# A change to a kernel

A Trainium2 kernel in Tile. Each change is traced through the code before it is run; then its result is given, and at the end why.

## The reference

~~~python
import numpy as np
def setup_inputs():
    batch, seq_len, d_model = (16, 2048, 256)
    return {'w': np.random.randn(d_model).astype(np.float32) * 0.1, 'u': np.random.randn(d_model).astype(np.float32), 'k': np.random.randn(batch, seq_len, d_model).astype(np.float32), 'v': np.random.randn(batch, seq_len, d_model).astype(np.float32)}
def reference(w: np.ndarray, u: np.ndarray, k: np.ndarray, v: np.ndarray) -> np.ndarray:
    batch, seq_len, d_model = k.shape
    output = np.zeros_like(v)
    for b in range(batch):
        aa = np.zeros(d_model, dtype=np.float32)
        bb = np.zeros(d_model, dtype=np.float32)
        pp = np.full(d_model, -1e+38, dtype=np.float32)
        for t in range(seq_len):
            kk = k[b, t, :].copy()
            vv = v[b, t, :].copy()
            ww = u + kk
            qq = np.maximum(pp, ww)
            e1 = np.exp(pp - qq)
            e2 = np.exp(ww - qq)
            output[b, t, :] = (e1 * aa + e2 * vv) / (e1 * bb + e2 + 1e-08)
            ww = pp - w + kk
            qq = np.maximum(ww, kk)
            e1 = np.exp(ww - qq)
            e2 = np.exp(kk - qq)
            aa = e1 * aa + e2 * vv
            bb = e1 * bb + e2
            pp = qq
    return output.astype(np.float32)
import numpy as _np_drawn
_drawn = setup_inputs
def setup_inputs():
    _np_drawn.random.seed(64133007)
    return _drawn()
~~~

## The kernel

This version passes the check below.

~~~python
from contextlib import ExitStack
import concourse.bass as bass
import concourse.tile as tile
from concourse import bass_utils, mybir
from concourse._compat import with_exitstack
F32 = mybir.dt.float32
F32R = mybir.dt.float32r
BF16 = mybir.dt.bfloat16
ALU = mybir.AluOpType
ACT = mybir.ActivationFunctionType
@with_exitstack
def kernel_body(
    ctx: ExitStack,
    tc: tile.TileContext,
    w: bass.AP,
    u: bass.AP,
    k: bass.AP,
    v: bass.AP,
    out: bass.AP,
):
    nc = tc.nc
    pinned = {}
    def K(ins):
        block, e, new = nc.cur_bb.bb, ins.ins.engine, []
        for i in reversed(block.instructions):
            if i.engine == e:
                new.append(i)
                if i.name == pinned.get(e):
                    break
        for a, b in zip(new[1:], new):
            tc.add_manual_dep(b, a.name, mybir.DependencyInfo(
                mybir.DependencyClass.NoSync, mybir.DependencyReason.DATA), reason="order")
        pinned[e] = new[0].name
        return ins
    PE, DVE, SC, POOL, SP = nc.tensor, nc.vector, nc.scalar, nc.gpsimd, nc.sync
    B, T, Dm = k.shape
    HS = 63
    TC = 2 * HS
    T0 = T % TC
    NST = T // TC
    D = 2 * Dm
    GB = T0
    NG = 3
    NH = NG * GB
    AHEAD = 4
    LAG = 10
    HALVES = 8
    RS = 2.0 ** -43
    LNRS = 43 * 0.6931471805599453
    CAP = 68.0
    NEAR = 44.0
    consts = ctx.enter_context(tc.tile_pool(name="consts", bufs=1))
    kpool = ctx.enter_context(tc.tile_pool(name="kpool", bufs=AHEAD))
    vpool = ctx.enter_context(tc.tile_pool(name="vpool", bufs=AHEAD))
    vbpool = ctx.enter_context(tc.tile_pool(name="vbpool", bufs=2))
    ezpool = ctx.enter_context(tc.tile_pool(name="ezpool", bufs=7))
    rpool = ctx.enter_context(tc.tile_pool(name="rpool", bufs=5))
    small = ctx.enter_context(tc.tile_pool(name="small", bufs=2))
    tiny = ctx.enter_context(tc.tile_pool(name="tiny", bufs=1))
    psd = ctx.enter_context(tc.tile_pool(name="psd", bufs=1, space=bass.MemoryType.PSUM))
    psn = ctx.enter_context(tc.tile_pool(name="psn", bufs=1, space=bass.MemoryType.PSUM))
    pst = ctx.enter_context(tc.tile_pool(name="pst", bufs=1, space=bass.MemoryType.PSUM))
    first_phase = ctx.enter_context(ExitStack())
    def log_banks(name):
        first_phase.close()
        return first_phase.enter_context(tc.tile_pool(name=name, bufs=1, space=bass.MemoryType.PSUM))
    psx = [log_banks("psh")]
    pairs = []
    for c in range(NST):
        for p in range(4):
            if (c, p) == (0, 2):
                pairs += [(-1, 0), (-1, 1)]
            pairs.append((c, p))
    NP = len(pairs)
    kr_of, vr_of = {}, {}
    def is_head(n):
        return pairs[n][0] < 0
    def tiles_of(n):
        return 1 if pairs[n] == (-1, 1) else 2
    def head_view(x, g):
        b = 6 * g
        e = min(b + 6, B)
        return e - b, x[b:e, 0:T0, :].rearrange("n t d -> t n d")
    def load(n):
        kr = kpool.tile([128, 4, Dm], F32, tag="kr", name="kr")
        vr = vpool.tile([128, 4, Dm], F32, tag="vr", name="vr")
        kr_of[n], vr_of[n] = kr, vr
        c, p = pairs[n]
        if is_head(n):
            if p == 1:
                K(POOL.memset(kr[64:96, 0:2, :], 0.0))
                K(POOL.memset(vr[64:96, 0:2, :], 0.0))
            for t, x in ((kr, k), (vr, v)):
                for g in range(NG):
                    b = 6 * g + 4 * p
                    e = min(b + 2 * tiles_of(n), B)
                    if b < e:
                        K(SP.dma_start(out=t[g * GB:(g + 1) * GB, 0:e - b, :],
                                        in_=x[b:e, 0:T0, :].rearrange("n t d -> t n d")))
        else:
            t0 = T0 + c * TC
            r = min(128, T - t0)
            for t, x, eng in ((kr, k, SP if n <= AHEAD else POOL), (vr, v, SP)):
                K(eng.dma_start(
                    out=t[0:r, :, :], in_=x[4 * p:4 * p + 4, t0:t0 + r, :].rearrange("n t d -> t n d")))
    crow = consts.tile([128, Dm], F32, tag="crow", name="crow")
    K(DVE.memset(crow[96:128, :], 0.0))
    for r, x in ((96, w), (97, u)):
        K(SC.dma_start(out=crow[r:r + 31:30, :], in_=bass.AP(
            tensor=x.tensor, offset=x.offset, ap=[[0, 2], list(x.ap[0])])))
    def row_of(a, b):
        return crow[a:b, :].unsqueeze(1).broadcast_to([b - a, 4, Dm])
    for n in range(2):
        load(n)
    K(SC.preload_act_table_set("natural_log_exp_and_others"))
    def matrix(name, dt, width=128):
        return consts.tile([128, width], dt, tag=name, name=name)
    GE, NE = ALU.is_ge, ALU.not_equal
    def select(ap, cmp, fill, base, cm, n, step):
        K(POOL.affine_select(out=ap, in_=ap, pattern=[[step, n]], compare_op=cmp,
                             fill=fill, base=base, channel_multiplier=cm))
    def fill(ap, value):
        K(DVE.memset(ap.bitcast(F32) if ap.dtype == F32R else ap, value))
    M1, I1, IO, IOh = [matrix(x, F32) for x in ("M1", "I1", "IO", "IOh")]
    cc = matrix("cc", F32, 8)
    K(POOL.memset(cc, 0.0))
    def unit(j, r):
        select(cc[:, j:j + 1], NE, 1.0, r, -1, 1, 0)
    unit(2, TC)
    unit(3, TC + 1)
    K(POOL.memset(M1, -1.0))
    select(M1, GE, 0.0, -1, -1, 128, 1)
    K(POOL.iota(IO[:, 0:TC], pattern=[[0, 2], [1, HS]], base=0, channel_multiplier=0,
                allow_small_or_imprecise_dtypes=True))
    K(POOL.memset(I1, 0.0))
    select(I1, NE, 1.0, 0, -1, 128, 1)
    K(POOL.memset(cc[:, 4:5], 0.5))
    K(POOL.memset(cc[:, 5:6], CAP - LNRS))
    select(cc[:, 4:5], GE, 0.0, -HS, 1, 1, 0)
    select(cc[:, 4:5], GE, 0.0, TC - 1, -1, 1, 0)
    def head_blocks(f):
        fill(f[0:GB, GB:NH], 0.0)
        fill(f[GB:2 * GB, 2 * GB:NH], 0.0)
    NLE, NLZ, NLEh, NLZh = [matrix(x, F32R) for x in ("NLE", "NLZ", "NLEh", "NLZh")]
    def step_matrices(E, Z, rows, N, io):
        cw, cu = cc[:, rows:rows + 1], cc[:, rows + 1:rows + 2]
        K(DVE.scalar_tensor_tensor(E[:, 0:N], io[:, 0:N], cw, M1[:, 0:N], ALU.mult, ALU.add))
        K(DVE.scalar_tensor_tensor(Z[:, 0:N], I1[:, 0:N], cu, E[:, 0:N], ALU.add, ALU.add))
        K(DVE.tensor_scalar(E[:, 0:N], E[:, 0:N], cw, None, ALU.add))
    for f in (NLE, NLZ):
        fill(f[:, TC:128], 0.0)
    step_matrices(NLE, NLZ, 2, TC, IO)
    for f in (NLE, NLZ):
        fill(f[0:HS, HS:TC], 0.0)
    K(DVE.tensor_single_scalar(NLE[96:128, TC:128], cc[96:128, 2:3].broadcast_to([32, 2]),
                               -0.5 * HS, op=ALU.mult))
    fill(NLE[0:HS, TC:TC + 1], 0.5)
    K(DVE.scalar_tensor_tensor(NLE[:, TC + 1:128], cc[:, 2:3], -0.5 * HS, cc[:, 4:5], ALU.mult, ALU.add))
    for n in range(2, AHEAD):
        load(n)
    kms = [consts.tile([128, 4, Dm], F32R, tag=f"km{j}", name=f"km{j}") for j in range(2)]
    for t in kms:
        K(SC.activation(t[96:128, :, :], row_of(96, 128), ACT.Copy))
    kmh = [rpool.tile([128, 2, D], F32, tag="rd", name="kmh").rearrange(
        "p i (n d) -> p (i n) d", n=2).bitcast(F32R) for j in range(2)]
    OHE, OHV, OHhE, OHhV = [matrix(x, BF16, 56) for x in ("OHE", "OHV", "OHhE", "OHhV")]
    def matrices_for_sums():
        for t, x in ((OHE, 8), (OHV, 24)):
            fill(t, 0.0)
            fill(t[0:HS, x:x + 1], 1.0)
            K(DVE.tensor_single_scalar(t[:, x + 8:x + 9], cc[:, 4:5], 2.0, op=ALU.mult))
        K(DVE.tensor_copy(OHE[:, 40:49:8], cc[:, 2:4]))
    def patterns_for_head():
        unit(0, NH)
        unit(1, NH + 1)
        K(POOL.iota(IOh[:, 0:NH], pattern=[[0, NG], [1, GB]], base=0, channel_multiplier=0,
                    allow_small_or_imprecise_dtypes=True))
        K(POOL.memset(OHhE, 0.0))
        K(POOL.memset(OHhV, 0.0))
        for g in range(NG):
            K(POOL.memset(OHhE[g * GB:(g + 1) * GB, 8 + 3 * g:9 + 3 * g], 1.0))
            K(POOL.memset(OHhV[g * GB:(g + 1) * GB, 24 + 3 * g:25 + 3 * g], 1.0))
            select(OHhE[:, 40 + 3 * g:41 + 3 * g], NE, 1.0, NH + g, -1, 1, 0)
    def matrices_for_head():
        step_matrices(NLEh, NLZh, 0, NH, IOh)
        for f in (NLEh, NLZh):
            head_blocks(f)
            fill(f[:, NH:128], 0.0)
        for g in range(NG):
            fill(NLEh[g * GB:(g + 1) * GB, NH + g:NH + g + 1], 0.5)
        K(DVE.tensor_single_scalar(NLEh[96:98, NH:NH + NG], cc[96:98, 0:1].broadcast_to([2, NG]),
                                   -0.5 * GB, op=ALU.mult))
    Id, IdN, Lh, LhN, Lf, LfN = [matrix(x, BF16) for x in ("Id", "IdN", "Lh", "LhN", "Lf", "LfN")]
    def matrices_for_outputs():
        K(DVE.tensor_copy(Id, I1))
        K(DVE.tensor_single_scalar(IdN, I1, RS, op=ALU.mult))
        for t, s in ((Lh, 1.0), (LhN, RS)):
            K(DVE.tensor_single_scalar(t, M1, -s, op=ALU.mult))
            head_blocks(t)
            fill(t[:, NH:128], 0.0)
    def more_matrices_for_outputs():
        Lx = matrix("Lx", F32)
        K(DVE.tensor_scalar(Lx, M1, -1.0, None, ALU.mult))
        fill(Lx[0:HS, HS:TC], 0.0)
        K(DVE.tensor_scalar(Lx[:, 0:HS], Lx[:, 0:HS], cc[:, 2:3], None, ALU.add))
        K(DVE.tensor_scalar(Lx[:, HS:TC], Lx[:, HS:TC], cc[:, 3:4], None, ALU.add))
        fill(Lx[:, TC:128], 0.0)
        K(DVE.tensor_copy(Lf, Lx))
        K(DVE.tensor_single_scalar(LfN, Lx, RS, op=ALU.mult))
    EZ, X_of, KM = {}, {}, {}
    def round_k(n):
        r = NH if is_head(n) else TC
        i = 2 * tiles_of(n)
        if is_head(n):
            KM[n] = kmh.pop(0)
        else:
            KM[n] = kms[n % 2]
        K(DVE.tensor_copy(KM[n][0:r, 0:i, :], kr_of.pop(n)[0:r, 0:i, :]))
    def logs(n):
        kr = NH + 2 if is_head(n) else 128
        if n == HALVES:
            psx[0] = log_banks("psx")
        if n < HALVES:
            X = [psx[0].tile([128, 2, D], F32, tag=f"X{q}", name=f"X{q}") for q in range(2)]
        else:
            t = psx[0].tile([128, 2, 2, D], F32, tag="X", name="X")
            X = [t[:, 0], t[:, 1], t]
        km = KM.pop(n).rearrange("p (i n) d -> p i (n d)", i=2)
        for q, m in enumerate((NLEh, NLZh) if is_head(n) else (NLE, NLZ)):
            for i in range(tiles_of(n)):
                K(PE.matmul(X[q][:, i, :], m[0:kr, :], km[0:kr, i, :], start=True, stop=True))
        X_of[n] = X
    def ez_of(n):
        j = 2 * (n % 2)
        return EZ[n // 2][:, :, j:j + tiles_of(n), :]
    def exps(n):
        if n % 2 == 0:
            EZ[n // 2] = ezpool.tile([128, 4, 4, D], BF16, tag="ez", name="ez")
        i = tiles_of(n)
        X = X_of.pop(n)
        if n < HALVES:
            for q in range(2):
                K(SC.activation(ez_of(n)[:, 2 * q], X[q][:, 0:i, :], ACT.Exp))
        else:
            K(SC.activation(ez_of(n)[:, 0:4:2], X[2][:, :, 0:i, :], ACT.Exp))
    VB = {}
    def cast_v(n):
        r = NH if is_head(n) else TC
        i = 2 * tiles_of(n)
        vb = vbpool.tile([128, 4, Dm], BF16, tag="vb", name="vb")
        K(DVE.tensor_copy(vb[0:r, 0:i, :], vr_of.pop(n)[0:r, 0:i, :]))
        VB[n] = vb
    def times_v(n):
        ez = ez_of(n)
        i = tiles_of(n)
        r = NH if is_head(n) else TC
        vb = VB.pop(n).rearrange("p (i n) d -> p i (n d)", i=2)
        K(DVE.tensor_mul(ez[0:r, 1:4:2], ez[0:r, 0:4:2],
                         vb[0:r, 0:i, :].unsqueeze(1).broadcast_to([r, 2, i, D])))
    TOT, SUMS = {}, {}
    def step_of(n):
        return pairs[n][0]
    def group_of(c, j):
        return 2 * j if c == 0 else 1 + 2 * c + j
    first_of, last_of = {}, {}
    for n, (c, p) in enumerate(pairs):
        first_of.setdefault(c, n)
        last_of[c] = n
    def sums(n):
        c = step_of(n)
        head = c < 0
        if n == first_of[c]:
            TOT[c] = psn.tile([128, D], F32, tag="num", name="num")[0:48] if head else pst.tile(
                [48, D], F32, tag="tot", name="tot")
        for i in range(tiles_of(n)):
            for q in range(2):
                x = 2 * pairs[n][1] + i
                m = ((OHE, OHV), (OHhE, OHhV))[head][q][:, 8 - x:56 - x]
                r = (NH + NG if head else 128) if q == 0 else (NH if head else TC)
                K(PE.matmul(TOT[c], m[0:r, :], ez_of(n)[0:r, q, i, :],
                            start=n == first_of[c] and i == 0 and q == 0,
                            stop=n == last_of[c] and i == tiles_of(n) - 1 and q == 1,
                            skip_group_check=True))
    st, AB = {}, {}
    def copy_sums(c):
        ts = small.tile([48, D], F32, tag="ts", name="ts")
        K(SC.activation(ts, TOT.pop(c), ACT.Copy))
        st[c, "ts"] = ts
    def turn_sums(c):
        ts = st.pop((c, "ts"))
        tt = bank("num", [128, D]) if wide else bank("den", [128, 2, D])[:, 0]
        for d in range(4):
            K(PE.matmul(tt[:, 48 * d:48 * d + 48], ts[:, 128 * d:128 * d + 128], I1[0:48, 0:48],
                        start=d == 0, stop=d == 3, skip_group_check=True))
        st[c, "tt"] = tt
    def split_sums(c):
        tt = st.pop((c, "tt"))[:, 0:192].rearrange("p (k r) -> p r k", k=4)
        t = small.tile([128, 6, 32], F32, tag="tsum", name="tsum")
        K(DVE.tensor_copy(t.rearrange("p r (b k) -> p (r b) k", k=4), tt))
        st[c, "t"] = t
    S = consts.tile([128, 2 * NST + 1, 32], F32, tag="S", name="S")
    def state_logs(c):
        if c < 0:
            K(SC.activation(S[:, 0], st[c, "t"][:, 4], ACT.Ln))
            return
        lf = tiny.tile([128, 2, 32], F32, tag="lf", name="lf")
        K(SC.activation(lf, st[c, "t"][:, 4:6], ACT.Ln))
        st[c, "lf"] = lf
    def state_offsets(c):
        lf = st.pop((c, "lf"))
        for h in range(2):
            i = 2 * c + h
            K(DVE.scalar_tensor_tensor(S[:, i + 1], S[:, i], 0.0, lf[:, h], ALU.max, ALU.add))
        near = tiny.tile([128, 3, 32], F32, tag="near", name="near")
        K(DVE.tensor_scalar(near, S[:, 2 * c:2 * c + 3], NEAR, -NEAR, ALU.min, ALU.max))
        st[c, "near"] = near
    def state_weights(c):
        g = small.tile([128, 3, 32], F32, tag="g", name="g")
        if c < 0:
            K(SC.activation(g[:, 0], S[:, 0], ACT.Exp, scale=2.0))
        else:
            w = tiny.tile([128, 2, 32], F32, tag="w", name="w")
            near = st.pop((c, "near"))
            K(SC.activation(w, near[:, 0:2], ACT.Exp, scale=-2.0))
            K(SC.activation(g, near, ACT.Exp, scale=2.0))
            st[c, "w"] = w
        st[c, "g"] = g
    def by_two(x):
        n = list(x.shape)
        return x.unsqueeze(1).broadcast_to([n[0], 2] + n[1:])
    def state_start(c):
        AB[0] = small.tile([128, 2, 2, 32], F32, tag="AB", name="AB")
        t = st.pop((c, "t"))[:, 0:4].rearrange("p (q h) x -> p q h x", q=2)
        K(DVE.scalar_tensor_tensor(AB[0][:, :, 0], by_two(st.pop((c, "g"))[:, 0]), 1.0, t[:, :, 0],
                                   ALU.min, ALU.mult))
    def state_step(c, h):
        if h == 0:
            t = st.pop((c, "t"))[:, 0:4].rearrange("p (q h) x -> p q h x", q=2)
            tb = small.tile([128, 2, 2, 32], F32, tag="tb", name="tb")
            K(DVE.scalar_tensor_tensor(tb, by_two(st.pop((c, "w"))), 1.0, t, ALU.min, ALU.mult))
            st[c, "tb"] = tb
        cur = AB[c]
        if h == 1:
            AB[c + 1] = small.tile([128, 2, 2, 32], F32, tag="AB", name="AB")
        da = tiny.tile([128, 2, 32], F32, tag=f"da{h}", name=f"da{h}")
        K(DVE.tensor_add(da, cur[:, :, h], st[c, "tb"][:, :, h]))
        K(DVE.scalar_tensor_tensor(cur[:, :, 1] if h == 0 else AB[c + 1][:, :, 0], by_two(st[c, "g"][:, h + 1]), 1.0,
                                   da, ALU.min, ALU.mult))
    def inject_logs(c):
        y = tiny.tile([128, 2, 32], F32, tag="y", name="y")
        K(SC.activation(y, AB[c][:, 0], ACT.Ln, scale=RS))
        st[c, "y"] = y
    def inject_weights(c):
        f = tiny.tile([128, 2, 32], F32, tag="phi", name="phi")
        K(SC.activation(f, st.pop((c, "y")), ACT.Exp, scale=-1.0, bias=cc[:, 5:6]))
        st[c, "phi"] = f
    def carries(c):
        ab = tiny.tile([128, 4, 2, 16], BF16, tag="ab16", name="ab16")
        f, f2 = st.pop((c, "phi")), tiny.tile([128, 2, 32], F32, tag="phi2", name="phi2")
        K(DVE.scalar_tensor_tensor(f2, st[c, "g"][:, 0:2], 1.0, f, ALU.max, ALU.min))
        K(DVE.tensor_mul(ab, AB[c].rearrange("p q h (j x) -> p (h j) q x", j=2),
                         f2.rearrange("p h (j x) -> p (h j) x", j=2).unsqueeze(2).broadcast_to([128, 4, 2, 16])))
        st[c, "ab"] = ab
    def turn_carries(c):
        d = bank("num", [128, D]) if wide else bank("den", [128, 2, D])[:, 0]
        K(PE.matmul(d[:, 0:128], st.pop((c, "ab")).rearrange("p m q x -> p (m q x)"), Id, start=True, stop=True))
        st[c, "d"] = d
    def inject(c):
        row = small.tile([128, 128], BF16, tag="row", name="row")
        K(DVE.tensor_copy(row, st.pop((c, "d"))[:, 0:128]))
        for j in range(2):
            for h in range(2):
                p = 64 * h + 32 * j
                K(SP.dma_start(out=EZ[group_of(c, j)][TC + h:TC + h + 1, 0:2, :, :].rearrange(
                                   "o q i (x c) -> o (q i x) c", c=128),
                               in_=row[p:p + 32, :]))
    DEN, RD, NUM = {}, {}, {}
    wide, turn = [], {"den": 0, "num": 0}
    def widen():
        first_phase.close()
        for name, bufs in (("den", 1), ("num", 2)):
            wide.append(ctx.enter_context(tc.tile_pool(name="wide" + name, bufs=bufs, space=bass.MemoryType.PSUM)))
    def bank(tag, shape):
        pools = [psd, wide[0]] if wide and tag == "den" else [psn, wide[1], wide[1]] if wide else [psd if tag == "den" else psn]
        turn[tag] += 1
        return pools[turn[tag] % len(pools)].tile(shape, F32, tag=tag, name=tag)
    def den(n):
        rl, ri = (NH, NH) if is_head(n) else (128, TC)
        d = bank("den", [128, 2, D])
        for m, r, q in (((Lh if is_head(n) else Lf), rl, 0), (Id, ri, 2)):
            for i in range(tiles_of(n)):
                K(PE.matmul(d[:, i, :], m[0:r, :], ez_of(n)[0:r, q, i, :], start=q == 0, stop=q == 2,
                            skip_group_check=True))
        DEN[n] = d
    def recip(n):
        r = NH if is_head(n) else TC
        i = tiles_of(n)
        rd = rpool.tile([128, 2, D], F32, tag="rd", name="rd")
        d = DEN.pop(n)
        for a in ((0, 1), (1, 2)) if n == NP - 1 else ((0, i),):
            a = slice(*a)
            K(SC.activation(rd[0:r, a, :], d[0:r, a, :], ACT.Ln, scale=RS))
            K(SC.activation(rd[0:r, a, :], rd[0:r, a, :], ACT.Exp, scale=-1.0))
        RD[n] = rd
    def num(n, i):
        if i >= tiles_of(n):
            return
        rl, ri = (NH, NH) if is_head(n) else (128, TC)
        d = bank("num", [128, D])
        for m, r, q in (((LhN if is_head(n) else LfN), rl, 1), (IdN, ri, 3)):
            K(PE.matmul(d, m[0:r, :], ez_of(n)[0:r, q, i, :], start=q == 1, stop=q == 3,
                        skip_group_check=True))
        NUM[n, i] = d
    def mult(n, i):
        if i >= tiles_of(n):
            return
        r = NH if is_head(n) else TC
        K(DVE.tensor_mul(RD[n][0:r, i, :], NUM.pop((n, i))[0:r, :], RD[n][0:r, i, :]))
    def store(n):
        o = RD.pop(n).rearrange("p i (n d) -> p (i n) d", n=2)
        if n % 2 == 1:
            EZ.pop(n // 2)
        if is_head(n):
            for g in range(NG):
                b = 6 * g + 4 * pairs[n][1]
                e = min(b + 2 * tiles_of(n), B)
                if b < e:
                    K(POOL.dma_start(out=out[b:e, 0:T0, :].rearrange("n t d -> t n d"),
                                     in_=o[g * GB:(g + 1) * GB, 0:e - b, :]))
        else:
            c, p = pairs[n]
            t0 = T0 + c * TC
            for a, b, eng in ((0, 2, POOL), (2, 4, SP)) if n == NP - 1 else ((0, 4, POOL),):
                K(eng.dma_start(out=out[4 * p + a:4 * p + b, t0:t0 + TC, :].rearrange("n t d -> t n d"),
                                in_=o[0:TC, a:b, :]))
    later = {}
    for c in range(-1, NST):
        s = last_of[c]
        work = [(s + 1, "sums", copy_sums), (s + 1, "last", turn_sums)]
        first, second = lambda c: state_step(c, 0), lambda c: state_step(c, 1)
        if c < 0:
            work += [(s + 2, "sums", split_sums), (s + 2, "act", state_logs),
                     (s + 3, "exp", state_weights), (s + 3, "pool", state_start)]
        else:
            work += [(s + 1, "last", split_sums), (s + 2, "first" if c else "exp", state_logs),
                     (s + 2, "sums", state_offsets), (s + 2, "sums", state_weights), (s + 2, "pool", first),
                     (s + 2, "act", inject_logs), (s + 3, "exp", inject_weights),
                     (s + 3, "pool", carries), (s + 3, "last", turn_carries), (s + 3, "last", inject)]
            if c + 1 < NST:
                work.append((s + 4 if c else s + 3, "pool", second))
            else:
                work = [(s + 1, "act", copy_sums), (s + 2, "sums", turn_sums), (s + 2, "last", split_sums),
                        (s + 3, "first", state_logs), (s + 3, "sums", state_offsets), (s + 3, "act", state_weights),
                        (s + 3, "last", first), (s + 4, "act", inject_logs), (s + 4, "act", inject_weights),
                        (s + 4, "last", carries), (s + 5, "sums", turn_carries), (s + 5, "sums", inject)]
        for slot, where, f in work:
            later.setdefault((slot, where), []).append((f, c))
    def small_work(n, where):
        for f, c in later.pop((n, where), []):
            f(c)
    for slot, where, f in ((0, "exp", matrices_for_sums), (1, "pool", matrices_for_head),
                           (4, "dve", matrices_for_outputs),
                           (5, "dve", more_matrices_for_outputs)):
        later.setdefault((slot, where), []).append((lambda c, f=f: f(), None))
    patterns_for_head()
    round_k(0)
    logs(0)
    cast_v(0)
    for t in kmh:
        K(DVE.tensor_copy(t[96:98], row_of(96, 98)))
    out_at = {n + (LAG - 4 if is_head(n) else LAG): n for n in range(NP)}
    for n in range(NP + LAG + 1):
        q, qp = out_at.get(n), out_at.get(n - 1)
        live, out_q, out_qp = n < NP, q is not None, qp is not None
        if n == NP:
            widen()
        if n + AHEAD < NP:
            load(n + AHEAD)
        small_work(n, "first")
        if live:
            exps(n)
        elif out_q:
            den(q)
            recip(q)
        small_work(n, "exp")
        if 0 < n <= NP:
            sums(n - 1)
        if n + 1 < NP:
            round_k(n + 1)
        small_work(n, "sums")
        if out_qp:
            num(qp, 0)
            if not live:
                num(qp, 1)
        if live and out_q:
            den(q)
            recip(q)
        if out_qp:
            mult(qp, 0)
            if live:
                num(qp, 1)
        small_work(n, "pool")
        if live:
            times_v(n)
        if out_qp:
            mult(qp, 1)
            store(qp)
        if n + 1 < NP:
            logs(n + 1)
            cast_v(n + 1)
        small_work(n, "dve")
        small_work(n, "act")
        small_work(n, "last")
    assert not later
_INS = ['w', 'u', 'k', 'v']
_OUTS = [((16, 2048, 256), 'float32')]
def kernel(**inputs):
    import numpy as _np
    import concourse.bacc as _bacc
    import concourse.tile as _tile
    from concourse import mybir as _mybir
    from concourse.bass_utils import run_bass_kernel_spmd as _run
    nc = _bacc.Bacc("TRN2", target_bir_lowering=False, num_devices=1)
    arrays, args = {}, []
    for name in _INS:
        a = _np.ascontiguousarray(inputs[name])
        if a.dtype.kind in "iu":
            a = a.astype(_np.int64)
        arrays[f"in_{name}_dram"] = a
        args.append(nc.dram_tensor(f"in_{name}_dram", a.shape, _mybir.dt.from_np(a.dtype), kind="ExternalInput").ap())
    for i, (shape, dtype) in enumerate(_OUTS):
        dt = _mybir.dt.from_np(_np.dtype(dtype))
        args.append(nc.dram_tensor(f"out_{i}_dram", shape, dt, kind="ExternalOutput").ap())
    with _tile.TileContext(nc) as tc:
        kernel_body(tc, *args)
    r = _run(nc, [arrays], core_ids=[0])
    got = tuple(r.results[0][f"out_{i}_dram"] for i in range(len(_OUTS)))
    return got[0]
~~~

## The check

Each version is built for the chip and then run in the instruction-level simulator with its race detector on. The run must end, and the outputs must be finite and agree with the reference within bounds. A version can fail by a data race, a semaphore race, a deadlock, NaN or inf, wrong values, a read of memory that it has not written, or a refusal by the build. The simulator fills memory that was never written with NaN and refuses most reads of bytes that still belong to an earlier tile. Tile gives a tile its slot at its first write; tiles of one tag take their slots in the order in which the code first writes them, while other ready work may be reordered; a deadlock over slots is found when the kernel is built.

## Change 1, to the kernel above

~~~diff
--- before.py
+++ after.py
@@ -306,11 +306,10 @@
         lf = tiny.tile([128, 2, 32], F32, tag="lf", name="lf")
         K(SC.activation(lf, st[c, "t"][:, 4:6], ACT.Ln))
         st[c, "lf"] = lf
-    def state_offsets(c):
-        lf = st.pop((c, "lf"))
-        for h in range(2):
-            i = 2 * c + h
-            K(DVE.scalar_tensor_tensor(S[:, i + 1], S[:, i], 0.0, lf[:, h], ALU.max, ALU.add))
+    def state_offset(c, h):
+        i = 2 * c + h
+        K(DVE.scalar_tensor_tensor(S[:, i + 1], S[:, i], 0.0, st[c, "lf"][:, h], ALU.max, ALU.add))
+    def state_near(c):
         near = tiny.tile([128, 3, 32], F32, tag="near", name="near")
         K(DVE.tensor_scalar(near, S[:, 2 * c:2 * c + 3], NEAR, -NEAR, ALU.min, ALU.max))
         st[c, "near"] = near
@@ -333,19 +332,20 @@
         t = st.pop((c, "t"))[:, 0:4].rearrange("p (q h) x -> p q h x", q=2)
         K(DVE.scalar_tensor_tensor(AB[0][:, :, 0], by_two(st.pop((c, "g"))[:, 0]), 1.0, t[:, :, 0],
                                    ALU.min, ALU.mult))
-    def state_step(c, h):
-        if h == 0:
-            t = st.pop((c, "t"))[:, 0:4].rearrange("p (q h) x -> p q h x", q=2)
-            tb = small.tile([128, 2, 2, 32], F32, tag="tb", name="tb")
-            K(DVE.scalar_tensor_tensor(tb, by_two(st.pop((c, "w"))), 1.0, t, ALU.min, ALU.mult))
-            st[c, "tb"] = tb
-        cur = AB[c]
+    def state_sums(c):
+        t = st.pop((c, "t"))[:, 0:4].rearrange("p (q h) x -> p q h x", q=2)
+        tb = small.tile([128, 2, 2, 32], F32, tag="tb", name="tb")
+        K(DVE.scalar_tensor_tensor(tb, by_two(st.pop((c, "w"))), 1.0, t, ALU.min, ALU.mult))
+        st[c, "tb"] = tb
+    def state_add(c, h):
+        da = tiny.tile([128, 2, 32], F32, tag=f"da{h}", name=f"da{h}")
+        K(DVE.tensor_add(da, AB[c][:, :, h], st[c, "tb"][:, :, h]))
+        st[c, "da"] = da
+    def state_decay(c, h):
         if h == 1:
             AB[c + 1] = small.tile([128, 2, 2, 32], F32, tag="AB", name="AB")
-        da = tiny.tile([128, 2, 32], F32, tag=f"da{h}", name=f"da{h}")
-        K(DVE.tensor_add(da, cur[:, :, h], st[c, "tb"][:, :, h]))
-        K(DVE.scalar_tensor_tensor(cur[:, :, 1] if h == 0 else AB[c + 1][:, :, 0], by_two(st[c, "g"][:, h + 1]), 1.0,
-                                   da, ALU.min, ALU.mult))
+        K(DVE.scalar_tensor_tensor(AB[c][:, :, 1] if h == 0 else AB[c + 1][:, :, 0],
+                                   by_two(st[c, "g"][:, h + 1]), 1.0, st.pop((c, "da")), ALU.min, ALU.mult))
     def inject_logs(c):
         y = tiny.tile([128, 2, 32], F32, tag="y", name="y")
         K(SC.activation(y, AB[c][:, 0], ACT.Ln, scale=RS))
@@ -354,10 +354,13 @@
         f = tiny.tile([128, 2, 32], F32, tag="phi", name="phi")
         K(SC.activation(f, st.pop((c, "y")), ACT.Exp, scale=-1.0, bias=cc[:, 5:6]))
         st[c, "phi"] = f
+    def carry_weights(c):
+        f, f2 = st.pop((c, "phi")), tiny.tile([128, 2, 32], F32, tag="phi2", name="phi2")
+        K(DVE.scalar_tensor_tensor(f2, st[c, "g"][:, 0:2], 1.0, f, ALU.max, ALU.min))
+        st[c, "phi2"] = f2
     def carries(c):
         ab = tiny.tile([128, 4, 2, 16], BF16, tag="ab16", name="ab16")
-        f, f2 = st.pop((c, "phi")), tiny.tile([128, 2, 32], F32, tag="phi2", name="phi2")
-        K(DVE.scalar_tensor_tensor(f2, st[c, "g"][:, 0:2], 1.0, f, ALU.max, ALU.min))
+        f2 = st.pop((c, "phi2"))
         K(DVE.tensor_mul(ab, AB[c].rearrange("p q h (j x) -> p (h j) q x", j=2),
                          f2.rearrange("p h (j x) -> p (h j) x", j=2).unsqueeze(2).broadcast_to([128, 4, 2, 16])))
         st[c, "ab"] = ab
@@ -434,34 +437,40 @@
                 K(eng.dma_start(out=out[4 * p + a:4 * p + b, t0:t0 + TC, :].rearrange("n t d -> t n d"),
                                 in_=o[0:TC, a:b, :]))
     later = {}
+    def at(slot, where, f, *args):
+        later.setdefault((slot, where), []).append((f, args))
+    def small_work(n, where):
+        for f, args in later.pop((n, where), []):
+            f(*args)
+    PLANS = {
+        "head": ((1, "a0", copy_sums), (1, "p1", turn_sums), (2, "d1", split_sums), (2, "a1", state_logs),
+                 (3, "a0", state_weights), (3, "d4", state_start)),
+        "first": ((1, "a0", copy_sums), (1, "p1", turn_sums), (2, "d1", split_sums), (2, "a0", state_logs),
+                  (2, "d4", state_offset, 0), (2, "d4", state_offset, 1), (2, "d4", state_near),
+                  (2, "a1", state_weights), (3, "d0", state_sums), (3, "d1", state_add, 0),
+                  (3, "d2", state_decay, 0), (3, "a0", inject_logs), (3, "a1", inject_weights),
+                  (4, "d0", carry_weights), (4, "d0", carries), (4, "p0", turn_carries), (4, "d1", inject),
+                  (4, "d4", state_add, 1), (4, "d5", state_decay, 1)),
+        "steady": ((1, "a0", copy_sums), (1, "p1", turn_sums), (2, "d1", split_sums), (2, "a0", state_logs),
+                   (2, "d4", state_offset, 0), (2, "d5", state_offset, 1), (3, "d0", state_near),
+                   (3, "a0", state_weights), (3, "d4", state_sums), (3, "d5", state_add, 0),
+                   (4, "d0", state_decay, 0), (4, "a0", inject_logs), (4, "a0", inject_weights),
+                   (4, "d5", carry_weights), (5, "d0", carries), (5, "p0", turn_carries), (5, "d1", inject),
+                   (5, "d4", state_add, 1), (5, "d5", state_decay, 1)),
+        "last": ((1, "a0", copy_sums), (1, "p1", turn_sums), (2, "d0", split_sums), (2, "a0", state_logs),
+                 (2, "d2", state_offset, 0), (2, "d2", state_offset, 1), (2, "d2", state_near),
+                 (2, "a1", state_weights), (3, "d0", state_sums), (3, "d0", state_add, 0),
+                 (3, "d0", state_decay, 0), (3, "a1", inject_logs), (3, "a1", inject_weights),
+                 (4, "d0", carry_weights), (4, "d0", carries), (4, "p0", turn_carries), (4, "d1", inject)),
+    }
     for c in range(-1, NST):
-        s = last_of[c]
-        work = [(s + 1, "sums", copy_sums), (s + 1, "last", turn_sums)]
-        first, second = lambda c: state_step(c, 0), lambda c: state_step(c, 1)
-        if c < 0:
-            work += [(s + 2, "sums", split_sums), (s + 2, "act", state_logs),
-                     (s + 3, "exp", state_weights), (s + 3, "pool", state_start)]
-        else:
-            work += [(s + 1, "last", split_sums), (s + 2, "first" if c else "exp", state_logs),
-                     (s + 2, "sums", state_offsets), (s + 2, "sums", state_weights), (s + 2, "pool", first),
-                     (s + 2, "act", inject_logs), (s + 3, "exp", inject_weights),
-                     (s + 3, "pool", carries), (s + 3, "last", turn_carries), (s + 3, "last", inject)]
-            if c + 1 < NST:
-                work.append((s + 4 if c else s + 3, "pool", second))
-            else:
-                work = [(s + 1, "act", copy_sums), (s + 2, "sums", turn_sums), (s + 2, "last", split_sums),
-                        (s + 3, "first", state_logs), (s + 3, "sums", state_offsets), (s + 3, "act", state_weights),
-                        (s + 3, "last", first), (s + 4, "act", inject_logs), (s + 4, "act", inject_weights),
-                        (s + 4, "last", carries), (s + 5, "sums", turn_carries), (s + 5, "sums", inject)]
-        for slot, where, f in work:
-            later.setdefault((slot, where), []).append((f, c))
-    def small_work(n, where):
-        for f, c in later.pop((n, where), []):
-            f(c)
-    for slot, where, f in ((0, "exp", matrices_for_sums), (1, "pool", matrices_for_head),
-                           (4, "dve", matrices_for_outputs),
-                           (5, "dve", more_matrices_for_outputs)):
-        later.setdefault((slot, where), []).append((lambda c, f=f: f(), None))
+        for slot, where, f, *args in PLANS["head" if c < 0 else "first" if c == 0 else
+                                           "last" if c + 1 == NST else "steady"]:
+            at(last_of[c] + slot, where, f, c, *args)
+    at(0, "d0", matrices_for_sums)
+    at(0, "d5", matrices_for_head)
+    at(4, "d5", matrices_for_outputs)
+    at(5, "d5", more_matrices_for_outputs)
     patterns_for_head()
     round_k(0)
     logs(0)
@@ -471,46 +480,47 @@
     out_at = {n + (LAG - 4 if is_head(n) else LAG): n for n in range(NP)}
     for n in range(NP + LAG + 1):
         q, qp = out_at.get(n), out_at.get(n - 1)
-        live, out_q, out_qp = n < NP, q is not None, qp is not None
+        live, more, out_q, out_qp = n < NP, n + 1 < NP, q is not None, qp is not None
         if n == NP:
             widen()
         if n + AHEAD < NP:
             load(n + AHEAD)
-        small_work(n, "first")
         if live:
             exps(n)
-        elif out_q:
-            den(q)
-            recip(q)
-        small_work(n, "exp")
-        if 0 < n <= NP:
-            sums(n - 1)
-        if n + 1 < NP:
+        small_work(n, "d0")
+        if more:
             round_k(n + 1)
-        small_work(n, "sums")
-        if out_qp:
+        if out_qp and live:
             num(qp, 0)
-            if not live:
-                num(qp, 1)
-        if live and out_q:
+        small_work(n, "p0")
+        small_work(n, "d1")
+        small_work(n, "a0")
+        if out_q:
             den(q)
             recip(q)
         if out_qp:
+            if not live:
+                num(qp, 0)
+                num(qp, 1)
             mult(qp, 0)
             if live:
                 num(qp, 1)
-        small_work(n, "pool")
+        small_work(n, "d2")
+        if more:
+            cast_v(n + 1)
+        small_work(n, "d3")
+        if more:
+            logs(n + 1)
         if live:
             times_v(n)
+            sums(n)
+        small_work(n, "d4")
         if out_qp:
             mult(qp, 1)
             store(qp)
-        if n + 1 < NP:
-            logs(n + 1)
-            cast_v(n + 1)
-        small_work(n, "dve")
-        small_work(n, "act")
-        small_work(n, "last")
+        small_work(n, "d5")
+        small_work(n, "a1")
+        small_work(n, "p1")
     assert not later
 _INS = ['w', 'u', 'k', 'v']
 _OUTS = [((16, 2048, 256), 'float32')]
~~~

### Trace

1. The diff, hunk by hunk.
- `state_offsets` becomes `state_offset(c, h)` and `state_near(c)`: buffers `S`, `lf`, `near`. `lf` is now indexed, not popped.
- `state_step` becomes `state_sums`, `state_add`, `state_decay`: tags `tb`, `da0`, `da1`, `AB`, and key `st[c, "da"]`.
- `carries` loses its first half to `carry_weights`: `phi`, `phi2`, key `st[c, "phi2"]`.
- The scheduling table becomes `PLANS` ("head", "first", "steady", "last"), with markers d0, d1, d2, d4, d5, a0, a1, p0, p1. The matrix builders move to (0,d0), (0,d5), (4,d5), (5,d5).
- The main loop is reordered: `cast_v(n+1)` and `logs(n+1)` come before `times_v(n)`, and `sums(n)` runs in trip n, not n+1. PSUM tags `num`, `den`, `tot`, `X*` and pool `vbpool` are concerned.

2. Constants. T = 2048 and TC = 126 give NST = 16, T0 = GB = 32, NH = 96. `pairs` has 64 + 2 = 66 entries, with heads at n = 2, 3. Hence `last_of[-1]` = 3, `last_of[0]` = 5, and for c ≥ 1 `first_of` = 2+4c, `last_of` = 5+4c, ending at 65. Outputs start at trips 8, 9 (heads), 10, 11, then 14 onwards.

3. The marker order in a trip, from the new loop: `exps`, d0, `round_k`, `num(qp,0)` when live, p0, d1, a0, `den`/`recip`, `mult(qp,0)`, `num(qp,1)`, d2, `cast_v`, d3, `logs`, `times_v`, `sums`, d4, `mult(qp,1)`/`store`, d5, a1, p1. `K` pins every engine's instructions to this traced order. A dependency follows the order in which the code writes its accesses.

4. Could the earlier `cast_v` lock `vbpool` (bufs=2)? Trip 0 writes vb(1) while vb(0) still awaits `times_v(0)`: two slots. Trip 1 writes vb(2) into vb(0)'s slot, whose last reader was in trip 0. A middle trip n needs only n and n+1. This closes at `bufs=2`.

5. Could the earlier `logs(n+1)` lock the X banks? In trip n, `exps(n)` reads X(n) at the top, before `logs(n+1)` writes. `logs(8)` in trip 7 closes `psh` after `exps(7)`. At trip 66 `widen()` follows `exps(65)` of trip 65. PSUM banks: psd 2, psn 1, pst 1, logs 4; later logs 4 become wide den 2 plus wide num 2. The total stays 8.

6. Does `sums(n)` in trip n overwrite `tot` before it is copied? c = 0 accumulates in trips 0, 1, 4, 5 and is copied at trip 6 a0. c = 1 starts with `sums(6)` in trip 6, after a0. For the head, `num` is filled in trips 2, 3 and copied at trip 4 a0; the first `num(qp,0)` is trip 9. `OHE` and `OHV` are built at trip 0 d0, before `sums(0)`. `NLEh` is built at trip 0 d5, before `logs(2)` in trip 1. `Id` and `Lh` (trip 4), `Lf` (trip 5) precede the first `den` at trip 8. Closed.

7. The `den` bank (bufs=1) before widening. Head turn is trip 4 p1, split 5 d1. c = 0 turns at 6 p1, splits at 7 d1, before `den(2)` in trip 8. Its carries turn at 9 p0 and are read by `inject` at 9 d1, before `den(3)`. For steady c: turn at 6+4c p1 after that trip's `recip`, split at 7+4c d1 before `den`; carries at 10+4c p0, read at d1. No old reader comes after a new first write. After trip 66 `num` rotates over three slots; trip 66 uses A (carries of 14, read at d1), B, C (multiplied that trip), D (turn of 15, read at trip 67 d0). No slot cycle.

8. Injection before use: c = 0 injects at trip 9, and `den(0)` is trip 10. Steady c injects at 10+4c, with the first `den` of its group at 12+4c. c = 15 injects at 69, and `den(62)` is trip 72. Closed.

9. The state chain for steady c, s = 5+4c: logs s+2 a0, offsets s+2 d4/d5, near s+3 d0, weights s+3 a0, sums d4, add d5, `state_decay(c,0)` s+4 d0, then `inject_logs` s+4 a0. Marker d0 precedes a0, so `AB[c][:, :, 1]` is written first. `AB[c]` half 0 comes from `state_decay(c-1,1)` at s+1 d5, before the add at s+3 d5. Closed.

10. The "last" plan: `state_decay(15,0)` at trip 68 d0, `inject_logs` at 68 a1. Ordered. `AB[15]` half 0 comes from trip 66 d5.

11. The "head" and "first" plans. Head: `S[:,0]` at trip 5 a1, `g` at 6 a0, `state_start` at 6 d4. That last step writes `AB[0][:, :, 0]` only, half h = 0. First, s = 5: split 7 d1, logs 7 a0, offsets and near 7 d4, weights 7 a1, `state_sums` 8 d0, `state_add(0,0)` 8 d1, `state_decay(0,0)` at `(3, "d2", state_decay, 0)`, trip 8 d2. Then `(3, "a0", inject_logs)`, also trip 8.

12. Is half 1 of `AB[0]` written when `inject_logs(0)` reads it? The read is `K(SC.activation(y, AB[c][:, 0], ACT.Ln, scale=RS))`, whose `AB[c][:, 0]` is [128, 2, 32]: index 0 of `q` and both halves. Half 1's sole writer is `AB[c][:, :, 1] if h == 0` inside `state_decay(0,0)`. By step 3, `small_work(n, "a0")` comes before `small_work(n, "d2")`. Position in the table tuple does not matter, because the marker decides. The read is therefore traced before the write, and the later write becomes a write-after-read that waits for it. The old schedule had `first` at s+2 "pool" and `inject_logs` at s+2 "act", in the right order.

13. What lies in those bytes? `AB[0]` is the first tile of tag `AB` in `small`, a pool open for the whole kernel, so its slot has no earlier tile. Half 1 has never been written; the simulator holds NaN there. `Ln` reads it, then `inject_weights` makes `phi` from it, and it heads for `phi2` and `carries`. No KeyError hides this: `AB[0]` exists since trip 6. The later write waits for this read, so the fault occurs on every schedule.

14. Remaining names: `st[c, "da"]` is stored and popped per half, `phi2` is written before `carries` in d0 of trip 9, and every marker used in `PLANS` is called. `assert not later` holds, since the last trip needed is 69 and the loop reaches 76. No operand shape or engine changes.

15. Weighing: the slot, bank and ordering checks close, so the build should go through. The certain fault is the ScalarE `Ln` in trip 8 reading the never-written half of `AB[0]`. The first thing wrong is the uninitialised read itself; NaN is its consequence and the nearest alternative label. The forecast is a failure by a read of unwritten memory.

Verdict before the run: it reads memory that it has not written, or goes out of bounds (chance of passing: 3 in 100).

### Result

The version read memory that it had not written, or went out of bounds.

~~~text
RuntimeError: Attempt to read data for sbuf tensor AB_404 (id: 70) accessed memory that's partially uninitialized
~~~

## Trying a fix

Steps 12 and 13 found this fault. `AB_404` (id 70) is a tile of tag `AB`, by those steps `AB[0]`; its partially uninitialized part is half 1, read by `inject_logs` at trip 8 a0 ahead of `state_decay` at trip 8 d2.

~~~diff
--- before.py
+++ after.py
@@ -449,5 +449,5 @@
                   (2, "d4", state_offset, 0), (2, "d4", state_offset, 1), (2, "d4", state_near),
                   (2, "a1", state_weights), (3, "d0", state_sums), (3, "d1", state_add, 0),
-                  (3, "d2", state_decay, 0), (3, "a0", inject_logs), (3, "a1", inject_weights),
+                  (3, "d2", state_decay, 0), (3, "a1", inject_logs), (3, "a1", inject_weights),
                   (4, "d0", carry_weights), (4, "d0", carries), (4, "p0", turn_carries), (4, "d1", inject),
                   (4, "d4", state_add, 1), (4, "d5", state_decay, 1)),
~~~

At marker a1 of trip 8 the `Ln` follows the d2 write of half 1, and table order keeps it ahead of `inject_weights`. `carry_weights` still reads `phi` later, at trip 9 d0. The steady and last plans already write half 1 before their logs. No tile, slot or bank is added. The remaining risk is a second fault in the reordered loop that this read hid; the bank and slot counts recounted for it close. Chance of passing: 93 in 100.

The patched version passed the check.

The run confirms that the `Ln` on `AB[0]` was the fault and that the reordered loop hid no second one that the check finds; the patched version was not run on a chip. The patch cures the fault. It gives up only the early place of `inject_logs` in trip 8: the `Ln` already stood behind that trip's `exps`, and at a1 it stands behind that trip's `recip` as well. The "steady" and "last" plans needed no mending.

## Why change 1 failed

The marker decides the order, and the loop calls `small_work(n, "a0")` before `small_work(n, "d2")`. A dependency follows the order of tracing, so a write traced later only waits for the read. In the original, `first` at (s + 2, "pool") preceded `inject_logs` at (s + 2, "act").

A chip would take half 1 from leftover SBUF bytes into `Ln`, so half 1 of the cap `f` in `f2` would be garbage. By `ALU.max, ALU.min`, a large `f` caps nothing, while a small one can spoil the carries (not run).

The trace in hindsight. Steps 11 to 13 decided it, and they hold. One statement of step 9 is false: it says of steady c that half 0 comes from "`state_decay(c-1,1)` at s+1 d5". For c = 1 that call belongs to the "first" plan, `(4, "d5", state_decay, 1)`, so it runs in trip 5 + 4 = 9, which is s itself; from c = 2 on, s+1 is right. The slip is harmless, since the add comes at s+3. The build went through, as step 15 expected, and the patched version passed with every slot and bank as the trace counted them.

To carry over. When work is moved to named markers in a loop, sort each plan by trip and then by the order in which the loop calls the markers; place in the tuple decides only within one marker of one trip. Then check that every part of a tile that a read spans is written before that read.
